# A change to a kernel

A Trainium2 kernel in raw Bass. Each change is traced through the code before it is run; then its result is given, and at the end why.

## The inputs

From the reference program:

~~~python
D_MODEL = 1024
BATCH = 1
SEQ = 512
DEPTH = 1
GRID_W = 64
CTX_LEN = 256
HEAD_DIM = 64
NA_WIDTH = D_MODEL // 2
NA_HEADS = NA_WIDTH // HEAD_DIM
NA_WIN_ROWS = 8
NA_WIN_COLS = 16
LRU_WIDTH = D_MODEL - NA_WIDTH
LRU_BLOCKS = 8
LRU_BLOCK = LRU_WIDTH // LRU_BLOCKS
CONV_W = 4
CONV_LEFT = (CONV_W - 1) // 2
LRU_C = 8.0
MIX_WIDTH = NA_WIDTH + LRU_WIDTH
IN_COLS = 3 * NA_WIDTH + 2 * LRU_WIDTH
SPLITS = (NA_WIDTH, 2 * NA_WIDTH, 3 * NA_WIDTH, 3 * NA_WIDTH + LRU_WIDTH)
N_EXPERTS = 16
N_GROUPS = 4
EXPERTS_PER_GROUP = N_EXPERTS // N_GROUPS
TOP_K = 2
EXPERT_FF = D_MODEL // 2
N_MOD = 6
ATTN_SCALE = HEAD_DIM ** -0.5
EPS = 1e-6
NEG_INF = -1e30
kernel_name = "hybrid_natten_rglru_groupmoe_dit"
~~~

The reference program's inputs, by name, type and shape:

~~~text
x: float32 [1, 512, 1024]
c: float32 [1, 1024]
ctx: float32 [1, 256, 1024]
c_ctx: float32 [1024]
w_mod: float32 [1, 1024, 6144]
b_mod: float32 [1, 6144]
norm_mix: float32 [1, 1024]
norm_ffn: float32 [1, 1024]
w_in: float32 [1, 1024, 2560]
w_out: float32 [1, 1024, 1024]
q_gain: float32 [1, 64]
k_gain: float32 [1, 64]
na_bias: float32 [1, 8, 15, 31]
conv_w: float32 [1, 4, 512]
conv_b: float32 [1, 512]
lru_w_r: float32 [1, 2, 8, 64, 64]
lru_b_r: float32 [1, 2, 512]
lru_w_i: float32 [1, 2, 8, 64, 64]
lru_b_i: float32 [1, 2, 512]
lru_lambda: float32 [1, 2, 512]
router_w: float32 [1024, 16]
router_b: float32 [16]
exp_w1: float32 [1, 16, 1024, 512]
exp_w3: float32 [1, 16, 1024, 512]
exp_w2: float32 [1, 16, 512, 1024]
~~~

## The kernel

This version passes the check below. Parts that the changes do not touch are left out, as marked.

~~~python
import concourse.bass as bass
from concourse import mybir
from contextlib import ExitStack
F32 = mybir.dt.float32
F32R = mybir.dt.float32r
I32 = mybir.dt.int32
U32 = mybir.dt.uint32
ALU = mybir.AluOpType
ACT = mybir.ActivationFunctionType
AX = mybir.AxisListType
P = 128
D = 1024
KD = D // P
T = 512
C = 256
NT = T // P
NC = C // P
GW = 64
GR = T // GW
# ... lines 20 to 22 left out
KW = 16
# ... lines 24 to 26 left out
NE = 16
NG = 4
EG = NE // NG
# ... lines 30 to 32 left out
KC = 2 * KW
# ... lines 34 to 39 left out
R = 32
CB = P // R
QD = D // CB
MAXT = 60
ORDER = [EG * (i % NG) + i // NG for i in range(NE)]
TRASH = T * CB
# ... lines 46 to 48 left out
C_BMOD, C_NMIX, C_NFFN, C_CW, C_CB, C_BR, C_BI, C_LAM, C_C, C_CC, C_QG, C_KG, NCOL = (
    0, 48, 56, 64, 80, 84, 92, 100, 108, 116, 124, 125, 126)
def build(nc, x, c, ctx_in, c_ctx, w_mod, b_mod, norm_mix, norm_ffn, w_in, w_out, q_gain, k_gain, na_bias,
# ... lines 52 to 59 left out
    with ctx:
        def sb(name, shape, dt=F32):
            return ctx.enter_context(nc.sbuf_tensor(name, shape, dt))
        def sem(name):
            return ctx.enter_context(nc.semaphore(name))
        def placed(name, words, shape):
            tensor = sb(name, shape)
            return tensor, nc.sbuf_base - 4 * words
        ring, ring_at = placed("ring", NSLOT * CH, [P, NSLOT, CH])
        pre, pre_at = placed("pre", 22560, [P, 22560])
        hx, hx_at = placed("hx", 6144, [P, 6144])
        mix, mix_at = placed("mix", 2 * MW * T, [P, 2 * MW, T])
        gax = sb("gax", [P, D])
        gfx = sb("gfx", [P, D])
        acct = sb("acct", [P, 512])
        ident = sb("ident", [P, P])
        ones = sb("ones", [P, P])
        col = sb("col", [P, NCOL])
        cs = sb("cs", [P, KD, 2])
        mod1 = sb("mod1", [P, 16, 2])
        a1 = sb("a1", [P, KD, 2])
        ab2 = sb("ab2", [P, 2, KD])
        lam = sb("lam", [P, 6, 8])
        half_b = sb("half_b", [P, 16])
        small = sb("small", [P, 64])
        rsum = sb("rsum", [P, 3, 32])
        mx = sb("mx", [P, 3, 4])
        rw = sb("rw", [P, KD, NE])
        rb = sb("rb", [P, NE])
        epsc = sb("epsc", [P, 1])
        pts = [acct[:, :], pre[:, 21504:21504 + 512]]
        xs = pre[:, 0:6144].rearrange("p (j d) -> p j d", j=NT + NC)
        bm = pre[:, 0:6144].rearrange("p (v h k) -> p v h k", v=3, h=H)
        qT = pre[:, 6144:8192].rearrange("p (m t) -> p m t", m=MW)
        kT = pre[:, 8192:11264].rearrange("p (m t) -> p m t", m=MW)
        V = pre[:, 11264:15872].rearrange("p (j d) -> p j d", j=9)
        bias_raw = pre[:, 11264:11264 + H * BROW].rearrange("p (h k) -> p h k", h=H)
        gate_w = pre[:, 13568:15616].rearrange("p (g n) -> p g n", g=16)
        uc = pre[:, 15872:15872 + MW * 772].rearrange("p (m t) -> p m t", m=MW)
        LT0 = 15872 + MW * 772
        l_t, l_i, l_q, l_a = (pre[:, LT0 + 772 * n:LT0 + 772 * n + UO] for n in range(4))
        l_h = pre[:, LT0 + 772 * 4:LT0 + 772 * 4 + T]
        rows = pre[0:NCOL, LT0:LT0 + P]
        hxT = hx[:, :].rearrange("p (k t) -> p k t", k=KD)
        x2 = hx[:, 0:4096].rearrange("p (j d) -> p j d", j=NT)
        prob = hx[:, 4096:6144].rearrange("p (b k) -> p b k", b=4)
# ... lines 106 to 109 left out
        mod_row = pre[:, 6144:8192]
        mod3_acc = pre[:, 15872:15872 + 1024].rearrange("p (s n) -> p s n", s=2)
        cs_cols = pre[:, 8192:9216].rearrange("p (k n) -> p k n", k=KD)
        hsum = sb("hsum", [P, 2, 2, H])
        ytmp = pre[:, 15872:15872 + 512]
        sq_out = pre[:, 20480:20480 + D]
        xn = pre[:, 8192:12288].rearrange("p (b d) -> p b d", b=NT)
        h2T = pre[:, 13312:15360].rearrange("p (b k t) -> p b k t", b=2, k=KD)
        rt = pre[:, 12288:14336]
        xg = [pre[:, 20480:20736], hx[:, 4608:4864]]
        xrow = hx[:, 4864:5120]
        xm = pre[:, 20736:20992]
        hsT = pre[:, 20992:21248]
        esil = pre[:, 21248:21376]
        eact = pre[:, 21376:21504]
        eT = pre[:, 21504:21632]
        ysb = [pre[:, 21632:21888], pre[:, 21888:22144]]
        gfx4 = pre[:, 22144:22400]
        tri = sb("tri", [P, P])
        tok_id = sb("tok_id", [P, NT], I32)
        tok_f = sb("tok_f", [P, NT])
# ... lines 131 to 142 stand in the diff
        cur_g = [nc.alloc_sbuf_tensor_at(f"cur_g{par}", [P, 1], I32, offset=hx_at + 4 * (4096 + 208 + 8 * par))
                 for par in range(2)]
        cur_s = [nc.alloc_sbuf_tensor_at(f"cur_s{par}", [P, 1], I32, offset=hx_at + 4 * (4096 + 192 + 8 * par))
                 for par in range(2)]
        lane4 = sb("lane4", [P, 1])
        pad_i = nc.alloc_sbuf_tensor_at("pad_i", [P, 64], I32, offset=hx_at + 4 * 4320)
        pad_row = hx[:, 4384:4384 + 64]
        plan = sb("plan", [1, 3 * NE], I32)
        gatew = sb("gatew", [P, 2, NT])
        B = [ctx.enter_context(nc.psum_tensor(f"bank{i}", [P, 512], F32)) for i in range(8)]
        names = """pool_step slots_turned vz tr_ev2 xn_out1 rows_in ident_s consts_ready cols_ps cols_ready cs_ready
            ssq_ready srt_ready xn_ready tr_ps tr_ev mod_ps mod_ev mod3_summed rows2_ps cs_wide
            hx_ready lam_ready u_ps u_ev conv_done g_ps g_ev macc red_ps red_ev gbc_ps gbc_ev
            gate_ps gate_a gate_i gate_t gate_q lru_free lru_done kq_ps kq_sq kq_ss kq_rt kq_ev kq_t
# ... lines 157 to 165 stand in the diff
         red_ps, red_ev, gbc_ps, gbc_ev, gate_ps, gate_a, gate_i, gate_t, gate_q, lru_free, lru_done,
# ... lines 167 to 175 stand in the diff
        psem = [sem(f"mod_piece{i}") for i in range(2)]
        wsem = [sem(f"chunk_in{i}") for i in range(NSLOT)]
        csem = [sem(f"expert_chunk{i}") for i in range(11)]
        def cols(w, n0, n=512):
            return w[:, n0:n0 + n].rearrange("(k p) n -> p k n", p=P)
        wm, wi, wo = w_mod[0], w_in[0], w_out[0]
        GB = (0, 1)
        YB = (2, 7)
        RB = (3, 5)
        VB = (3, 0, 4, 3, 4, 3)
# ... lines 186 to 206 left out
        PW = 256
# ... lines 208 to 210 left out
        homes = [pre[:, 4 * CH:5 * CH], ring[:, 3, :], ring[:, 1, :], pre[:, 0:CH], pre[:, CH:2 * CH], ring[:, 0, :],
                 ring[:, 2, :], mixf, pre[:, 2 * CH:3 * CH], hx[:, 0:CH], pre[:, 3 * CH:4 * CH]]
# ... lines 213 to 228 left out
        SB = ((0, 1), (3, 4))
# ... lines 230 to 232 left out
        def _(sp):
            for j in range(NT):
                sp.dma_start(xs[:, j, :], x_cols[QC * j:QC * (j + 1)]).then_inc(xsem[j], 16)
            for j in range(NC):
                sp.dma_start(xs[:, NT + j, :], ctx_in[0, P * j:P * (j + 1), :]).then_inc(xsem[NT + j], 16)
            for r0, n, src in param_rows[5:]:
                sp.dma_start(pre[r0:r0 + n, LT0:LT0 + P], src).then_inc(rows_in, 16)
            def pieces(n0, n1):
                for n in range(n0, n1):
                    if n < 2:
                        sp.wait_ge(mod3_summed, 1)
                    else:
                        sp.wait_ge(macc, n - 1)
                    sp.dma_start(piece(n), cols(wm, 2 * D + PW * n, PW)).then_inc(psem[n % 2], 16)
            for i, (name, src, s_, free) in enumerate(stream):
# ... lines 248 to 251 left out
                if free:
                    sp.wait_ge(*free)
                sp.dma_start(ring[:, s_, :].rearrange("p (k n) -> p k n", k=KD), src).then_inc(wsem[s_], 16)
            pieces(12, NP)
            def fetch(n):
                e, part = n // 3, n % 3
                if part < 2:
                    for w, src in enumerate((exp_w1, exp_w3)):
                        sp.dma_start(chunk13(e, part)[:, :, w, :], src[0, ORDER[e], 512 * part:512 * (part + 1), :].rearrange(
                            "(k p) n -> p k n", p=P)).then_inc(csem[n % NH], 16)
                else:
                    sp.dma_start(chunk2(e), exp_w2[0, ORDER[e]].rearrange("(k p) n -> p k n", p=P)).then_inc(csem[n % NH], 16)
            sp.wait_ge(lru_done, MW)
            fetch(0)
            sp.wait_ge(macc, NP)
            fetch(1)
            sp.wait_ge(v_ps, NT + NC)
            fetch(2)
            sp.wait_ge(sc_max, 2 * NPAIR)
            sp.wait_ge(sc_ps, 2 * NPAIR)
            fetch(3)
            fetch(4)
            sp.wait_ge(y_ps, 2 * NT)
            for n in range(5, 8):
                fetch(n)
            sp.wait_ge(xn_out, 8 * NT + 16)
            sp.wait_ge(xn_out1, 8 * NT + 16)
            sp.wait_ge(h2_ps, 2 * NT)
            fetch(8)
            sp.wait_ge(acc_in, 16 * NT + 32)
            fetch(9)
            sp.wait_ge(slots_turned, 1)
            fetch(10)
            sp.wait_ge(plan_in, 1)
            for n in range(NH, 3 * NE):
                e, part = (n - NH) // 3, (n - NH) % 3
                if part == 0 or n == NH:
                    after = sp.value_load(plan[0:1, NE + ORDER[e + 1]:NE + ORDER[e + 1] + 1], min_val=2, max_val=MAXT)
                sp.wait_ge(yt_ps if part == 2 else h_ps, after)
                fetch(n)
            half = sp.value_load(plan[0:1, 3 * NE - 1:3 * NE], min_val=NE - 2, max_val=MAXT // 2 - 2)
            added = sp.snap(16 * half + 32)
            for par in range(2):
                sp.wait_ge(y_in[par], added)
            for j in range(NT):
                sp.dma_start(out_cols[QC * j:QC * (j + 1)],
                             acc_dram[T * j:T * (j + 1), :].rearrange("(c r q) n -> c r (q n)", r=GR, q=CB)).then_inc(
                                 fin_out, 16)
            sp.wait_ge(fin_out, 16 * NT)
        @block.gpsimd
        def _(pool):
            g = nc.gpsimd
            link_n = [0]
            def link(ins):
                link_n[0] += 1
                ins.then_inc(pch, 1)
                pool.wait_ge(pch, link_n[0])
            link(g.memset(ident[:], 0.0))
            g.affine_select(out=ident[:], in_=ident[:], compare_op=ALU.not_equal, fill=1.0, base=0,
                            pattern=[[-1, P]], channel_multiplier=1).then_inc(ident_s, 1)
            g.memset(ones[:], 1.0).then_inc(consts_ready, 1)
            g.memset(epsc[:], EPS).then_inc(consts_ready, 1)
# ... lines 314 to 323 stand in the diff
            pool.wait_ge(gw_z, 3)
            g.dma_start(gax[0:1, :], b_mod[0:1, 2 * D:3 * D]).then_inc(misc_in, 16)
            g.dma_start(gfx[0:1, :], b_mod[0:1, 5 * D:6 * D]).then_inc(misc_in, 16)
            for d in range(2):
                for gi, w in enumerate((lru_w_r, lru_w_i)):
                    for q in range(2):
                        g.dma_start(pre[HD * q:HD * (q + 1), 13568:15616].rearrange(
                            "p (d g m n) -> p d g m n", d=2, g=2, m=MW)[:, d, gi, :, HD * q:HD * (q + 1)],
                            w[0, d].rearrange("(m q) k n -> q k m n", q=2)[q]).then_inc(gw_in, 16)
            tz = table.rearrange("(a b) -> a b", a=1)
# ... lines 334 to 341 left out
            g.dma_start(rw[:], router_w.rearrange("(k p) e -> p k e", p=P)).then_inc(rw_in, 16)
            g.dma_start(rb[:],
                        bass.AP(tensor=router_b.tensor, offset=0, ap=[[0, P], [1, NE]])).then_inc(rw_in, 16)
            pool.wait_ge(tab_in, 48)
            for h in range(H):
                g.dma_start(bias_raw[:, h, :], bass.AP(tensor=table.tensor, offset=PAD - QC + TR * TC * h,
# ... lines 348 to 350 left out
            for v, q0 in enumerate((0, QC, GW - QC)):
                k0 = (KCOL0[0], KCOL0[1], KCOL0[3])[v]
                off = QC + k0 - q0
                def view(h, j0, j1):
                    a = bias_raw[:, h, BROW - 1 - off - j0:BROW - off - j0]
                    return bass.AP(tensor=a.tensor, offset=a.offset, ap=[list(a.ap[0]), [-TC, GR], [-1, j1 - j0]])
                for h in range(H):
                    dst = bm[:, v, h, :].rearrange("p (j r) -> p r j", r=GR)
                    if v == 0:
                        link(g.affine_select(out=dst, in_=view(h, 0, KC), compare_op=ALU.is_ge, fill=NEG,
                                             base=GR * (KW // 2) + GR - 1, pattern=[[0, GR], [GR, KC]],
                                             channel_multiplier=-1))
                        link(g.affine_select(out=dst[:, :, KW:KC], in_=dst[:, :, KW:KC], compare_op=ALU.is_ge,
                                             fill=NEG, base=GR * (KW // 2 - 1) - GR * KW,
                                             pattern=[[0, GR], [-GR, KC - KW]], channel_multiplier=1))
                    elif v == 1:
                        link(g.affine_select(out=dst, in_=view(h, 0, KC), compare_op=ALU.is_ge, fill=NEG,
                                             base=GR - 1, pattern=[[0, GR], [GR, KC]], channel_multiplier=-1))
                        link(g.affine_select(out=dst, in_=dst, compare_op=ALU.is_ge, fill=NEG,
                                             base=GR * (KW - 1), pattern=[[0, GR], [-GR, KC]],
                                             channel_multiplier=1))
                    else:
                        link(g.affine_select(out=dst, in_=view(h, 0, KC), compare_op=ALU.is_ge, fill=NEG,
                                             base=GR * (KW + KW // 2 - 1), pattern=[[0, GR], [-GR, KC]],
                                             channel_multiplier=1))
                        link(g.affine_select(out=dst[:, :, 0:KW], in_=dst[:, :, 0:KW], compare_op=ALU.is_ge,
                                             fill=NEG, base=-GR * (KW // 2) + GR - 1,
                                             pattern=[[0, GR], [GR, KW]], channel_multiplier=-1))
# ... lines 379 to 386 left out
            for j in range(NT):
                pool.wait_ge(xn2_ready, j + 1)
                g.dma_start(xn_dram[T * j:T * (j + 1), :].rearrange("(p q) n -> p (q n)", q=CB),
                            xn[:, j, :]).then_inc((xn_out, xn_out1)[j % 2], 16)
            for z in range(2):
                g.dma_start(xn_dram[TRASH + P * z:TRASH + P * (z + 1), :], xn[:, 0, 0:QD]).then_inc(
                    (xn_out, xn_out1)[z], 16)
            pool.wait_ge(x2_ready, 2 * NT)
            for j in range(NT):
                g.dma_start(acc_dram[T * j:T * (j + 1), :].rearrange("(p q) n -> p (q n)", q=CB),
# ... lines 397 to 402 stand in the diff
            g.tensor_tensor(pad_row, pad_row, lane4[:].to_broadcast([P, 64]), ALU.subtract).then_inc(pad_ready, 1)
            def gather(index, par):
                g.indirect_dma_start(out=xg[par], out_offset=None, in_=xn_dram, in_offset=bass.IndirectOffsetOnAxis(
                    ap=index.bitcast(U32), axis=0)).then_inc(xg_in[par], 16)
            def scatter(par):
                g.indirect_dma_start(out=acc_dram, out_offset=bass.IndirectOffsetOnAxis(
                    ap=cur_s[par][:].bitcast(U32), axis=0), in_=ysb[par], in_offset=None,
                    compute_op=ALU.add).then_inc(y_in[par], 16)
            pool.wait_ge(xn_out, 8 * NT + 16)
            pool.wait_ge(xn_out1, 8 * NT + 16)
            pool.wait_ge(acc_in, 16 * NT + 32)
            pool.wait_ge(slots_turned, 1)
            gather(slot_tok[:, 0:1], 0)
            gather(slot_tok[:, 1:2], 1)
            for n in (2, 3):
                pool.wait_ge(xr_ready, n - 1)
                gather(slot_tok[:, n:n + 1], n % 2)
            pool.wait_ge(plan_in, 1)
            half = pool.value_load(plan[0:1, 3 * NE - 1:3 * NE], min_val=NE - 2, max_val=MAXT // 2 - 2)
            def fetch_rows(h, par):
                indexed = pool.snap(2 * h + par - 3)
                pool.wait_ge(cur_g_ready, indexed)
                pool.sem_inc(pool_step, 1)
                gather(cur_g[par][:], par)
            def store_rows(h, par):
                indexed, scaled, stored = (pool.snap(n) for n in (2 * h + par + 1, 2 * h + par + 2, 16 * h))
                pool.wait_ge(cur_s_ready, indexed)
                pool.wait_ge(y_ev, scaled)
# ... lines 431 to 433 left out
            for u in range(2):
                pool.wait_ge(cur_g_ready, u + 1)
                gather(cur_g[u][:], u)
                pool.wait_ge(cur_s_ready, u + 1)
                pool.wait_ge(y_ev, u + 2)
# ... lines 439 to 447 left out
        def _(act):
            a = nc.scalar
            for r0, n, src in param_rows[:5]:
                act.dma_start(pre[r0:r0 + n, LT0:LT0 + P], src).then_inc(rows_in, 16)
            for r0, src in ((C_QG, q_gain), (C_KG, k_gain)):
                for q in range(2):
                    act.dma_start(pre[r0:r0 + 1, LT0 + HD * q:LT0 + HD * (q + 1)], src).then_inc(rows_in, 16)
# ... lines 455 to 457 left out
            for j in range(NT + NC):
# ... lines 459 to 461 left out
                a.activation(hx[:, 0:D], xs[:, j, :], ACT.Square, accum_out=small[:, j:j + 1]).then_inc(ssq_ready, 1)
# ... lines 463 to 546 left out
            def probs(p, z):
                i, b = 2 * p + z, 2 * (p % 2) + z
                bank = SB[p % 2][z]
# ... lines 550 to 592 left out
            a.activation(rt[:, 0:NT * NE], B[0][:, 0:NT * NE], ACT.Sigmoid).then_inc(aff_ready, 1)
            a.activation(esil[:, 0:1], epsc[:], ACT.Silu).then_inc(sil_warm, 1)
            def gate_half(n):
                act.wait_ge(h_ps, n + 1)
                a.activation(esil, H_[:, 0:P], ACT.Silu).then_inc(sil_ready, 1)
            def turned(n):
                act.wait_ge(t2_ps, n + 1)
                a.activation(eT, T_[:, 0:P], ACT.Copy).then_inc(t2_ev, 1)
            def next_rows(h, par):
                act.wait_ge(xg_in[par], 16 * h + 16)
                if not isinstance(h, int) or h + par:
                    act.wait_ge(t_ps, 2 * h + par)
                a.activation(xrow, xg[par], ACT.Copy).then_inc(xr_ready, 1)
            def gather_index(h, par):
                act.wait_ge(xg_in[par], 16 * h)
                act.wait_ge(xr_ready, 2 * h + par - 1)
                a.activation(cur_g[par][:], slot_tok[:, bass.ds(2 * h + par, 1)], ACT.Copy).then_inc(cur_g_ready, 1)
            def scatter_index(h, par):
                if not isinstance(h, int) or h:
                    act.wait_ge(y_in[par], 16 * h)
                a.activation(cur_s[par][:], slot_tok[:, bass.ds(2 * h + par, 1)], ACT.Copy).then_inc(cur_s_ready, 1)
            act.wait_ge(sil_warm, 1)
            act.wait_ge(slots_turned, 1)
            next_rows(0, 0)
            act.wait_ge(plan_in, 1)
            half = act.value_load(plan[0:1, 3 * NE - 1:3 * NE], min_val=NE - 2, max_val=MAXT // 2 - 2)
            next_rows(0, 1)
            def activation(gt):
                if not isinstance(gt, int) or gt:
                    act.wait_ge(act_ready, gt)
                gate_half(gt)
                if not isinstance(gt, int) or gt:
                    act.wait_ge(yt_ps, gt)
# ... lines 626 to 656 left out
        def _(dve):
            v = nc.vector
            link_n = [0]
            def link(ins):
                link_n[0] += 1
                ins.then_inc(dch, 1)
                dve.wait_ge(dch, link_n[0])
            for q in range(CB):
                v.memset(lane4[R * q:R * (q + 1), :], float(q - CB)).then_inc(lane_set, 1)
# ... lines 666 to 675 left out
            v.tensor_copy(cs_cols.rearrange("p k (s n) -> p (k s) n", s=2),
                          cs[:].rearrange("p k s -> p (k s)").unsqueeze(2).to_broadcast([P, 2 * KD, HD])).then_inc(
# ... lines 678 to 726 left out
            def mod_piece(n):
# ... lines 728 to 730 left out
                if n == 0:
                    dve.wait_ge(misc_in, 32)
                    dve.wait_ge(cs_ready, 1)
                if quarter in (0, 3):
                    dst = (gax if quarter == 0 else gfx)[:, PW * (n % 4):PW * (n % 4 + 1)]
                else:
                    dst = acct[:, PW * (n % 2):PW * (n % 2 + 1)]
# ... lines 738 to 763 left out
            def reduced(n):
                dve.wait_ge(red_ps, n + 1)
                dst = ab2[:, 1 - n // 2, 4 * (n % 2):4 * (n % 2 + 1)]
                jc = C_BMOD + 3 * KD + 4 * n
                v.tensor_tensor(dst, B[7][:, 0:4], col[:, jc:jc + 4], ALU.add).then_inc(red_ev, 1)
            def kq_evac(i):
                dve.wait_ge(kq_t, i + 1)
                j, dst, gain = (i, kT, col[:, C_KG:C_KG + 1]) if i < NT + NC else (i - NT - NC, qT, small[:, 30:31])
# ... lines 772 to 777 left out
            def kq_norm(i):
# ... lines 779 to 783 left out
                v.tensor_tensor(knat[:, b, :].rearrange("p (h d) -> p h d", h=H),
                                B[3 + b][:, :].rearrange("p (h d) -> p h d", h=H),
                                hsum[:, b, 1, :].unsqueeze(2).to_broadcast([P, H, HD]), ALU.mult).then_inc(kq_ev, 1)
# ... lines 787 to 837 left out
            def broadcast_row(i):
                dst = (gax, gfx)[i // 2]
                dve.wait_ge(gbc_ps, i + 1)
                v.tensor_copy(dst[:, 512 * (i % 2):512 * (i % 2 + 1)], B[GB[i]][:, :]).then_inc(gbc_ev, 1)
# ... lines 842 to 846 left out
            def score(p, z):
                t, m = p // MW, p % MW
                b = 2 * (p % 2) + z
                bank = SB[p % 2][z]
# ... lines 851 to 856 left out
                link(v.tensor_tensor(prob[:, b, 0:256], B[bank][:, 0:256], bm[:, var, 2 * m + z, :], ALU.add))
                link(v.tensor_reduce(mx[:, 0, b:b + 1], prob[:, b, 0:256], AX.X, ALU.max))
                link(v.tensor_reduce(mx[:, 1, b:b + 1], B[bank][:, 256:512], AX.X, ALU.max))
                v.tensor_scalar(mx[:, 2, b:b + 1], mx[:, 0, b:b + 1], mx[:, 1, b:b + 1], -1.0, ALU.max,
                                ALU.mult).then_inc(sc_max, 1)
            def prob_norm(p):
# ... lines 863 to 865 left out
                link(v.reciprocal(rsum[:, 2, sl], rsum[:, 2, sl]))
# ... lines 867 to 899 left out
            link(v.reciprocal(small[:, 24:27], small[:, 24:27]))
# ... lines 901 to 906 left out
            link(v.reciprocal(small[:, 27:28], small[:, 27:28]))
            normalise(3)
            NTE = NT * NE
            aff = rt[:, 0:NTE].rearrange("p (j e) -> p j e", j=NT)
            def rv(n, w=NE):
                return rt[:, 64 * n:64 * n + NT * w].rearrange("p (j e) -> p j e", j=NT)
            def bc(a2, w):
                return a2.to_broadcast([P, NT, w])
            sel, oh1, oh2, tmp, tmp2, rev16, rev4 = (rv(n) for n in range(1, 8))
            gs, gm, gmask = rv(9, NG), rv(10, NG), rv(11, NG)
            hi, lo, hi2 = rv(12, 8), rv(13, 8), rv(14, 8)
            m1 = rt[:, 960:960 + NT].unsqueeze(2)
            m2 = rt[:, 968:968 + NT].unsqueeze(2)
            upto, ntile, basev, halves_n = (counts[:, n, :] for n in range(4))
            wk = [rt[:, 1100 + 8 * n:1100 + 8 * n + 2 * NT].rearrange("p (k j) -> p k j", k=2) for n in range(4)]
            for e in range(NE):
                ins = v.memset(rev16[:, :, e:e + 1], float(NE - e))
            link(ins)
# ... lines 925 to 930 stand in the diff
                link(v.tensor_tensor(dst, src, bc(m1, w), ALU.is_equal))
                link(v.tensor_tensor(dst, dst, rev, ALU.mult))
                link(v.tensor_reduce(m2, dst, AX.X, ALU.max))
                link(v.tensor_tensor(dst, rev, bc(m2, w), ALU.is_equal))
            dve.wait_ge(aff_ready, 1)
            dve.wait_ge(rw_in, 32)
            link(v.tensor_tensor(sel, aff, rb[:].unsqueeze(1).to_broadcast([P, NT, NE]), ALU.add))
            s4 = sel.rearrange("p j (g e) -> p (j g) e", e=EG)
            hv, lv, h2v = (z.rearrange("p j (g e) -> p (j g) e", e=2) for z in (hi, lo, hi2))
            link(v.tensor_tensor(hv, s4[:, :, 0:2], s4[:, :, 2:4], ALU.max))
# ... lines 941 to 947 left out
            link(v.tensor_tensor(gmf, g1, g2, ALU.max))
            link(v.tensor_tensor(gsf, gsf, gmf, ALU.add))
            first_max(gs, rev4[:, :, 0:NG], gmask, NG)
            gmb = gmask.rearrange("p j g -> p (j g)").unsqueeze(2).to_broadcast([P, NT * NG, EG])
            t4 = tmp.rearrange("p j (g e) -> p (j g) e", e=EG)
            t24 = tmp2.rearrange("p j (g e) -> p (j g) e", e=EG)
            link(v.tensor_tensor(t4, s4, gmb, ALU.mult))
            link(v.tensor_scalar(gmask, gmask, 1.0, -NEG, ALU.subtract, ALU.mult))
            link(v.tensor_tensor(t24, t4, gmb, ALU.add))
# ... lines 957 to 1013 stand in the diff
            link(v.tensor_scalar(half, half, -ROUND / R, -2.0, ALU.add, ALU.add))
            link(v.scalar_tensor_tensor(out=end, in0=half, scalar=2.0, in1=end, op0=ALU.mult, op1=ALU.subtract))
# ... lines 1016 to 1029 stand in the diff
                return ab2[:, n, :].rearrange("p (c k) -> p k c", k=2).unsqueeze(3).to_broadcast([P, 2, CB, R])
            def quads(ap):
                return ap.rearrange("p (k c t) -> p k c t", k=2, c=CB)
            def rows_ready(n):
                dve.wait_ge(t_ps, n + 1)
                v.tensor_tensor(quads(xm), quads(X_[:, 0:QD]), wide(0), ALU.mult).then_inc(xm_ready, 1)
                dve.wait_ge(xm_ready, n + 1)
                v.tensor_tensor(quads(hsT), quads(xm), wide(1), ALU.add).then_inc(hs_ready, 1)
            def gated(n):
                dve.wait_ge(sil_ready, n + 1)
                v.tensor_tensor(eact, esil, H_[:, P:2 * P], ALU.mult).then_inc(act_ready, 1)
            def scaled(h, par):
                if not isinstance(h, int) or h:
                    dve.wait_ge(y_in[par], 16 * h)
                dve.wait_ge(yt_ps, 2 * h + par + 1)
                v.scalar_tensor_tensor(out=ysb[par], in0=Y_[:, 0:QD], scalar=gate_tab[:, bass.ds(2 * h + par, 1)],
                                       in1=gfx4, op0=ALU.mult, op1=ALU.mult).then_inc(y_ev, 1)
            dve.sem_inc(t2_ev, 1)
            dve.sem_inc(y_ev, 1)
            rows_ready(0)
            dve.wait_ge(plan_in, 1)
            dve.wait_ge(gf_ev, 1)
            half = dve.value_load(plan[0:1, 3 * NE - 1:3 * NE], min_val=NE - 2, max_val=MAXT // 2 - 2)
            def tile_step(gt):
                dve.wait_ge(t2_ps, gt)
# ... lines 1055 to 1071 left out
        def _(pe):
            te = nc.tensor
            pe.wait_ge(rows_in, 16 * 14)
            pe.wait_ge(ident_s, 1)
            te.transpose(B[7][:, 0:NCOL], rows, ident[0:NCOL, 0:NCOL]).then_inc(cols_ps, 1)
            def modulation(n):
# ... lines 1078 to 1081 left out
                for k in range(KD):
                    ins = te.matmul(B[6 + n % 2][:, :], cs_cols[:, k, :], slot[:, k, :], start=(k == 0),
# ... lines 1084 to 1089 left out
            for k in range(KD):
# ... lines 1091 to 1093 left out
                for j in range(NT):
                    ins = te.transpose(B[(2 * k) % 6][:, P * j:P * (j + 1)], xs[:, j, P * k:P * (k + 1)], ident[:])
                ins.then_inc(tr_ps, 1)
                for j in range(NC):
                    ins = te.transpose(B[(2 * k + 1) % 6][:, P * j:P * (j + 1)], xs[:, NT + j, P * k:P * (k + 1)],
# ... lines 1099 to 1104 left out
            for n in range(12, 2 * KD):
                for c2 in range(2):
                    te.matmul(B[7][:, 2 * n + c2:2 * n + c2 + 1], mod3_acc[:, c2, P * (n - 12):P * (n - 11)],
                              ones[:, 0:1], start=True, stop=True)
            pe.wait_ge(mod_ev, 3)
            for n in range(12):
                ins = te.matmul(B[7][:, 2 * n:2 * n + 2], mod_row[:, P * n:P * (n + 1)], ident[:, 0:P:HD],
                                start=True, stop=True)
            ins.then_inc(rows2_ps, 1)
            def project(slot, m, bank, done, lo=0, n=T):
                for k in range(KD):
                    if m == 0 and done is u_ps:
                        pe.wait_ge(hx_ready, 2 * k + (1 if lo == 0 else 2))
                    ins = te.matmul(B[bank][:, 0:n], slot[:, k, P * m:P * (m + 1)], hxT[:, k, lo:lo + n],
                                    start=(k == 0), stop=(k == KD - 1))
                ins.then_inc(done, 1)
            def reduce_mod(n):
# ... lines 1122 to 1124 left out
                for q in range(4):
                    ins = te.matmul(B[7][:, q:q + 1], acct[:, P * q:P * (q + 1)], ones[:, 0:1], start=True, stop=True)
# ... lines 1127 to 1144 left out
            def gates(n):
# ... lines 1146 to 1153 left out
                te.matmul(B[0][:, :], wr, uc[:, m, XO:XO + T], start=True, stop=True)
                te.matmul(B[1][:, :], wi_, uc[:, m, XO:XO + T], start=True, stop=True)
                te.matmul(B[2][:, 0:C], wr, uc[:, m, 0:C], start=True, stop=True)
                te.matmul(B[2][:, C:2 * C], wi_, uc[:, m, 0:C], start=True, stop=True).then_inc(gate_ps, 1)
# ... lines 1158 to 1209 left out
            def scores(p):
# ... lines 1211 to 1215 left out
                for c0, k0, k1 in ((0, GR * KCOL0[t], GR * (KCOL0[t] + KC)), (256, T, T + C)):
                    for z in range(2):
                        o = HD * z
                        ins = te.matmul(B[SB[p % 2][z]][:, c0:c0 + 256], qT[o:o + HD, m, P * t:P * (t + 1)],
# ... lines 1220 to 1222 left out
            def turn_probs(p, z):
# ... lines 1224 to 1227 left out
                for q in range(4):
                    ins = te.transpose(B[5][:, P * q:P * (q + 1)], prob[:, b, P * q:P * (q + 1)], ident[:])
                ins.then_inc(pt_ps, 1)
            def values(p):
# ... lines 1232 to 1238 left out
                for q in range(4):
                    for z in range(2):
                        ins = te.matmul(B[6][HD * z:HD * (z + 1), P * m:P * (m + 1)],
# ... lines 1242 to 1245 left out
            def project_out(n):
# ... lines 1247 to 1256 left out
                ins = te.matmul(B[YB[hf]][:, :], mix[:, k, P * j:P * (j + 1)], out_at[hf][0][:, k, :], start=(k == MW),
# ... lines 1258 to 1271 left out
            def router(j):
# ... lines 1273 to 1278 left out
                for k in range(KD):
                    ins = te.transpose(B[RB[j % 2] + k // 4][:, P * (k % 4):P * (k % 4 + 1)],
# ... lines 1281 to 1283 left out
            def logits(j):
                if j == 0:
                    pe.wait_ge(rw_in, 32)
                for k in range(KD):
                    pe.wait_ge(h2_ev, KD * j + k + 1)
                    ins = te.matmul(B[0][:, NE * j:NE * (j + 1)], h2T[:, j % 2, k, :], rw[:, k, :],
# ... lines 1290 to 1294 left out
                project_out(n)
            logits(0)
            router(2)
            logits(1)
            router(3)
            logits(2)
            logits(3)
            pe.wait_ge(macc, NP)
            pe.wait_ge(x2_ready, 2 * NT)
            for q in range(CB):
# ... lines 1305 to 1321 stand in the diff
                    if first and k % 4 == 0:
                        pe.wait_ge(csem[(3 * e + k // 4) % NH], landed_at[3 * e + k // 4])
                    w = chunk13(e, k // 4)
                    at = P * (k % 2) + R * (k // 2)
                    for q in range(CB):
                        ins = te.matmul(H_[R * q:R * (q + 1), 0:2 * P].rearrange("p (w n) -> p w n", w=2),
                                        hsT[:, at:at + R], w[:, k % 4, :, P * q:P * (q + 1)], start=(k == 0),
                                        stop=(k == KD - 1))
                ins.then_inc(h_ps, 1)
            def turn_rows(n):
                pe.wait_ge(xr_ready, n + 1)
                for z in range(2):
                    ins = te.transpose(X_[:, P * z:P * (z + 1)], xrow[:, P * z:P * (z + 1)], ident[:])
                ins.then_inc(t_ps, 1)
            def turn_act(n):
                pe.wait_ge(act_ready, n + 1)
                te.transpose(T_[:, 0:P], eact, ident[:]).then_inc(t2_ps, 1)
            def rows_out(n1, e):
                pe.wait_ge(t2_ev, n1 + 1)
                pe.wait_ge(y_ev, n1)
                pe.wait_ge(csem[(3 * e + 2) % NH], landed_at[3 * e + 2])
                w = chunk2(e)
                for c in range(4):
                    for q in range(CB):
                        ins = te.matmul(Y_[R * q:R * (q + 1), 0:QD], eT[:, R * c:R * (c + 1)],
                                        w[:, c, QD * q:QD * (q + 1)], start=(c == 0), stop=(c == 3))
                ins.then_inc(yt_ps, 1)
            turn_rows(0)
            pe.wait_ge(plan_in, 1)
            pe.wait_ge(t2_ev, 1)
            pe.wait_ge(gf_ev, 1)
            for e in range(NE):
                tiles = pe.value_load(plan[0:1, e:e + 1], min_val=1, max_val=MAXT)
                base = pe.value_load(plan[0:1, NE + ORDER[e]:NE + ORDER[e] + 1], min_val=0, max_val=MAXT) if e else 0
                products(base, e, True)
                turn_rows(base + 1)
                if e:
                    rows_out(base, e - 1)
                turn_act(base)
                with pe.Fori(1, tiles) as t:
                    gt = base + t
# ... lines 1363 to 1366 left out
            total = pe.value_load(plan[0:1, 3 * NE - 1:3 * NE], min_val=NE - 2, max_val=MAXT // 2 - 2) * 2 + 4
# ... lines 1368 to 1386 left out
~~~

## The check

Each version is built for the chip and then run in the instruction-level simulator with its race detector on. The run must end, and the outputs must be finite and agree with the reference within bounds. A version can fail by a data race, a semaphore race, a deadlock, NaN or inf, wrong values, a read of memory that it has not written, or a refusal by the build. The simulator fills memory that was never written with NaN and refuses most reads of bytes that still belong to an earlier tile.

## Change 1, to the kernel above

~~~diff
--- before.py
+++ after.py
@@ -131,12 +131,14 @@
         tile_n, row_n = sb("tile_n", [P, 2, NT]), sb("row_n", [P, 2, NT])
         cnt_id = sb("cnt_id", [P, P], I32)[:]
         sel_m = rt[:, 256:256 + NT * NE]
-        before = rt[:, 1200:1200 + (NT + 1) * NE]
-        oh_row = h2T[:, 1, 0:2, :].rearrange("p k t -> p (k t)").rearrange("p (n r) -> p n r", r=R)
-        oh_tile = pre[:, 14592:14592 + 8 * MAXT].rearrange("p (b n) -> p b n", b=8)
-        oh_val = pre[:, 15424:15424 + 16 * MAXT].rearrange("p (b n) -> p b n", b=8)
+        before = rt[:, 1200:1200 + NT * NE]
+        row_tok = pre[:, 13568:13568 + 2 * NT * P].rearrange("p (n r) -> p n r", r=P)
+        oh_tile = pre[:, 15616:15616 + 8 * MAXT].rearrange("p (b n) -> p b n", b=8)
+        row_gate = pre[:, 14592:14592 + 2 * NT * P].rearrange("p (n r) -> p n r", r=P)
         counts = sb("counts", [P, 4, NE])
-        cnt_row = sb("cnt_row", [P, P])
+        cnt_row = sb("cnt_row", [P, 64])
+        lane_i = nc.alloc_sbuf_tensor_at("lane_i", [P, P], I32, offset=hx_at + 4 * 5120)
+        lane_row = hx[:, 5248:5248 + P]
         slot_tok = nc.alloc_sbuf_tensor_at("slot_tok", [P, 64], I32, offset=hx_at + 4 * 4096)
         gate_tab = hx[:, 4160:4160 + MAXT]
         idx_f = hx[:, 4224:4224 + MAXT]
@@ -157,9 +159,9 @@
             kq_done v_ps v_ev vodd_in tab_z tab_in raw_in bm_ready sc_ps sc_max prob_ready prob_done
             pt_ps pt_ev o_ps ot_ev xr_in y_ps x2_ready sq2 rt2 xn2_ready h2_ps h2_ev lg_ps aff_ready
             dch ach pch gw_z gw_in rank_m oh_ready oh_used rank_ps plan_in xn_out tok_ready t_ps
-            sil_ready act_ready t2_ps t2_ev fin_out misc_in rw_in h_ps xm_ready
-            hs_ready yt_ps y_ev cur_g_ready cur_s_ready acc_in gf_ps gf_ev lane_set sil_warm
-            pad_ready xr_ready""".split()
+            sil_ready act_ready t2_ps t2_ev fin_out misc_in rw_in h_ps xm_ready hs_ready yt_ps y_ev
+            cur_g_ready cur_s_ready acc_in gf_ps gf_ev lane_set sil_warm pad_ready xr_ready
+            pick_ready total_ps row_ready lanes_ready""".split()
         (pool_step, slots_turned, vz, tr_ev2, xn_out1, rows_in, ident_s, consts_ready, cols_ps,
          cols_ready, cs_ready, ssq_ready, srt_ready, xn_ready, tr_ps, tr_ev, mod_ps, mod_ev,
          mod3_summed, rows2_ps, cs_wide, hx_ready, lam_ready, u_ps, u_ev, conv_done, g_ps, g_ev, macc,
@@ -167,9 +169,10 @@
          kq_ps, kq_sq, kq_ss, kq_rt, kq_ev, kq_t, kq_done, v_ps, v_ev, vodd_in, tab_z, tab_in, raw_in,
          bm_ready, sc_ps, sc_max, prob_ready, prob_done, pt_ps, pt_ev, o_ps, ot_ev, xr_in, y_ps,
          x2_ready, sq2, rt2, xn2_ready, h2_ps, h2_ev, lg_ps, aff_ready, dch, ach, pch, gw_z, gw_in,
-         rank_m, oh_ready, oh_used, rank_ps, plan_in, xn_out, tok_ready, t_ps,
-         sil_ready, act_ready, t2_ps, t2_ev, fin_out, misc_in, rw_in, h_ps, xm_ready, hs_ready, yt_ps,
-         y_ev, cur_g_ready, cur_s_ready, acc_in, gf_ps, gf_ev, lane_set, sil_warm, pad_ready, xr_ready) = [sem(n) for n in names]
+         rank_m, oh_ready, oh_used, rank_ps, plan_in, xn_out, tok_ready, t_ps, sil_ready, act_ready,
+         t2_ps, t2_ev, fin_out, misc_in, rw_in, h_ps, xm_ready, hs_ready, yt_ps, y_ev, cur_g_ready,
+         cur_s_ready, acc_in, gf_ps, gf_ev, lane_set, sil_warm, pad_ready, xr_ready, pick_ready,
+         total_ps, row_ready, lanes_ready) = [sem(n) for n in names]
         xg_in = [sem(f"rows_in{par}") for par in range(2)]
         y_in = [sem(f"sums_in{par}") for par in range(2)]
         xsem = [sem(f"x_in{j}") for j in range(NT + NC)]
@@ -314,10 +317,10 @@
             link(g.memset(tri[:], 1.0))
             g.affine_select(out=tri[:], in_=tri[:], compare_op=ALU.is_gt, fill=0.0, base=0,
                             pattern=[[1, P]], channel_multiplier=-1).then_inc(consts_ready, 1)
-            link(g.iota(tok_id[:], [[P, NT]], base=1, channel_multiplier=1))
+            link(g.iota(tok_id[:], [[CB * P, NT]], base=CB, channel_multiplier=CB))
             link(g.tensor_copy(tok_f[:], tok_id[:]))
             link(g.iota(cnt_id, [[1, P]], base=0, channel_multiplier=0))
-            g.tensor_copy(cnt_row[:], cnt_id).then_inc(tok_ready, 1)
+            g.tensor_copy(cnt_row[:], cnt_id[:, 0:64]).then_inc(tok_ready, 1)
             g.memset(gax[:], 0.0).then_inc(gw_z, 1)
             g.memset(gfx[:], 0.0).then_inc(gw_z, 1)
             g.memset(pre[:, 13568:15616], 0.0).then_inc(gw_z, 1)
@@ -397,6 +400,8 @@
                             x2[:, j, :]).then_inc(acc_in, 16)
             for z in range(2):
                 g.dma_start(acc_dram[TRASH + P * z:TRASH + P * (z + 1), :], x2[:, 0, 0:QD]).then_inc(acc_in, 16)
+            link(g.iota(lane_i[:], [[0, CB], [1, R]], base=0, channel_multiplier=0))
+            g.tensor_copy(lane_row, lane_i[:]).then_inc(lanes_ready, 1)
             link(g.iota(pad_i[:], [[0, 32], [P, 2]], base=TRASH, channel_multiplier=1))
             link(g.tensor_copy(pad_row, pad_i[:]))
             pool.wait_ge(lane_set, CB)
@@ -925,6 +930,7 @@
             for e in range(NG):
                 ins = v.memset(rev4[:, :, e:e + 1], float(NG - e))
             link(ins)
+            v.memset(before[:, 0:NE], 0.0)
             link(v.memset(halves_n, 0.0))
             def first_max(src, rev, dst, w):
                 link(v.tensor_reduce(m1, src, AX.X, ALU.max))
@@ -957,57 +963,62 @@
             first_max(tmp2, rev16, oh1, NE)
             link(v.scalar_tensor_tensor(out=tmp2, in0=oh1, scalar=2.0 * NEG, in1=tmp2, op0=ALU.mult, op1=ALU.add))
             first_max(tmp2, rev16, oh2, NE)
-            link(v.tensor_tensor(tmp, oh1, oh2, ALU.add))
+            v.tensor_tensor(tmp, oh1, oh2, ALU.add).then_inc(pick_ready, 1)
+            dve.wait_ge(pick_ready, 1)
             bf = before.rearrange("p (j e) -> p j e", e=NE)
-            link(v.memset(bf[:, 0, :], 0.0))
-            for j in range(NT):
+            for j in range(NT - 1):
                 ins = v.tensor_tensor(bf[:, j + 1, :], bf[:, j, :], tmp[:, j, :], ALU.add)
-                if j < NT - 1:
+                if j < NT - 2:
                     link(ins)
             ins.then_inc(rank_m, 1)
             oh_both = rt[:, 2 * NTE:4 * NTE].rearrange("p (k j e) -> p k j e", k=2, j=NT)
             picked = rt[:, 5 * NTE:7 * NTE].rearrange("p (k j e) -> p k j e", k=2, j=NT)
             def both(a, w):
                 return a.unsqueeze(1).to_broadcast([P, 2, NT, w])
-            link(v.tensor_tensor(picked, oh_both, both(aff, NE), ALU.mult))
-            link(v.tensor_reduce(wk[0], picked, AX.X, ALU.add))
-            link(v.tensor_tensor(wk[2][:, 0, :], wk[0][:, 0, :], wk[0][:, 1, :], ALU.add))
-            link(v.reciprocal(wk[2][:, 0, :], wk[2][:, 0, :]))
-            link(v.tensor_tensor(gatew[:], wk[0], wk[2][:, 0:1, :].to_broadcast([P, 2, NT]), ALU.mult))
-            dve.wait_ge(rank_ps, 1)
+            dve.wait_ge(total_ps, 1)
             link(v.tensor_scalar(ntile.rearrange("p (m g) -> p m g", g=NG),
-                                 B[1][:, NTE:NTE + NE].rearrange("p (g m) -> p m g", g=NG), float(R + 1), R / 2 - 0.5,
+                                 B[2][:, 0:NE].rearrange("p (g m) -> p m g", g=NG), float(R + 1), R / 2 - 0.5,
                                  ALU.max, ALU.add))
             link(v.tensor_scalar(ntile, ntile, ROUND, None, ALU.add))
             link(v.tensor_scalar(ntile, ntile, -ROUND, 1.0 / R, ALU.add, ALU.mult))
             link(v.tensor_tensor_scan(upto, ones[:, 0:NE], ntile, 0.0, ALU.mult, ALU.add))
             link(v.tensor_tensor(basev.rearrange("p (g m) -> p m g", g=NG), upto.rearrange("p (m g) -> p m g", g=NG),
                                  ntile.rearrange("p (m g) -> p m g", g=NG), ALU.subtract))
+            link(v.tensor_tensor(picked, oh_both, both(basev.unsqueeze(1).to_broadcast([P, NT, NE]), NE), ALU.mult))
+            link(v.tensor_reduce(wk[1], picked, AX.X, ALU.add))
+            dve.wait_ge(rank_ps, 1)
             link(v.tensor_tensor(picked, oh_both, both(B[1][:, 0:NTE].rearrange("p (j e) -> p j e", j=NT), NE),
                                  ALU.mult))
             link(v.tensor_reduce(wk[0], picked, AX.X, ALU.add))
-            link(v.tensor_tensor(picked, oh_both, both(basev.unsqueeze(1).to_broadcast([P, NT, NE]), NE), ALU.mult))
-            link(v.tensor_reduce(wk[1], picked, AX.X, ALU.add))
             link(v.tensor_scalar(wk[2], wk[0], 0.5 - R / 2, ROUND, ALU.add, ALU.add))
             link(v.tensor_scalar(wk[2], wk[2], -ROUND, None, ALU.add))
+            v.tensor_tensor(row_n[:], wk[0], wk[2], ALU.subtract)
             link(v.scalar_tensor_tensor(out=tile_n[:], in0=wk[2], scalar=1.0 / R, in1=wk[1], op0=ALU.mult,
                                         op1=ALU.add))
-            link(v.tensor_tensor(row_n[:], wk[0], wk[2], ALU.subtract))
             dve.wait_ge(tok_ready, 1)
-            tile_f, row_f = (a[:].rearrange("p k j -> p (k j)") for a in (tile_n, row_n))
-            def match(dst, numbers, n0, n1, w):
-                return v.tensor_tensor(dst[:, n0:n1, :], cnt_row[:, 0:w].unsqueeze(1).to_broadcast([P, n1 - n0, w]),
-                                       numbers[:, n0:n1].unsqueeze(2).to_broadcast([P, n1 - n0, w]), ALU.is_equal)
-            link(match(oh_tile, tile_f, 0, 2 * NT, MAXT))
-            v.tensor_tensor(oh_val[:, :, 0:MAXT].rearrange("p (k j) n -> p k j n", k=2),
-                            oh_tile.rearrange("p (k j) n -> p k j n", k=2),
-                            both(tok_f[:].unsqueeze(2).to_broadcast([P, NT, MAXT]), MAXT),
-                            ALU.mult).then_inc(oh_ready, 1)
-            v.tensor_tensor(oh_val[:, :, MAXT:2 * MAXT], oh_tile,
-                            gatew[:].rearrange("p k j -> p (k j)").unsqueeze(2).to_broadcast([P, 2 * NT, MAXT]),
-                            ALU.mult).then_inc(oh_ready, 1)
-            match(oh_row, row_f, 0, 2 * NT, R).then_inc(oh_ready, 1)
+            dve.wait_ge(lanes_ready, 1)
+            v.tensor_tensor(oh_tile, cnt_row[:, 0:MAXT].unsqueeze(1).to_broadcast([P, 2 * NT, MAXT]),
+                            tile_n[:].rearrange("p k j -> p (k j)").unsqueeze(2).to_broadcast([P, 2 * NT, MAXT]),
+                            ALU.is_equal).then_inc(oh_ready, 1)
+            for n in range(2 * NT):
+                v.tensor_scalar(row_tok[:, n, :], lane_row, row_n[:, n // NT, n % NT:n % NT + 1],
+                                tok_f[:, n % NT:n % NT + 1], ALU.is_equal, ALU.mult).then_inc(row_ready, 1)
+            link(v.tensor_tensor(picked, oh_both, both(aff, NE), ALU.mult))
+            link(v.tensor_reduce(wk[0], picked, AX.X, ALU.add))
+            link(v.tensor_tensor(wk[2][:, 0, :], wk[0][:, 0, :], wk[0][:, 1, :], ALU.add))
+            link(v.reciprocal(wk[2][:, 0, :], wk[2][:, 0, :]))
+            link(v.tensor_tensor(gatew[:], wk[0], wk[2][:, 0:1, :].to_broadcast([P, 2, NT]), ALU.mult))
+            for n in range(2 * NT):
+                v.tensor_scalar(row_gate[:, n, :], lane_row, row_n[:, n // NT, n % NT:n % NT + 1],
+                                gatew[:, n // NT, n % NT:n % NT + 1], ALU.is_equal, ALU.mult).then_inc(row_ready, 1)
             link(v.memset(slot_tok[:, MAXT:64], 0))
+            dve.wait_ge(oh_used, 1)
+            found = B[6][:, 0:MAXT]
+            dve.wait_ge(pad_ready, 1)
+            link(v.scalar_tensor_tensor(out=idx_f, in0=found, scalar=0.0, in1=pad_row[:, 0:MAXT], op0=ALU.is_equal,
+                                        op1=ALU.mult))
+            v.scalar_tensor_tensor(out=slot_tok[:, 0:MAXT], in0=found, scalar=lane4[:], in1=idx_f, op0=ALU.add,
+                                   op1=ALU.add).then_inc(slots_turned, 1)
             end, half = (a[:, NE - 1:NE] for a in (upto, halves_n))
             link(v.tensor_scalar(half, end, 0.5, 0.25, ALU.mult, ALU.add))
             link(v.tensor_scalar(half, half, ROUND / R, None, ALU.add))
@@ -1016,14 +1027,8 @@
             link(v.scalar_tensor_tensor(out=ntile[:, NE - 1:NE], in0=end, scalar=4.0, in1=ntile[:, NE - 1:NE],
                                         op0=ALU.add, op1=ALU.add))
             v.tensor_copy(plan[0:1, :], counts[0:1, 1:4, :].rearrange("p a e -> p (a e)")).then_inc(plan_in, 1)
-            dve.wait_ge(oh_used, 1)
-            found = B[6][:, 0:MAXT]
-            dve.wait_ge(pad_ready, 1)
-            link(v.scalar_tensor_tensor(out=idx_f, in0=found, scalar=0.0, in1=pad_row[:, 0:MAXT], op0=ALU.is_equal,
-                                        op1=ALU.mult))
-            link(v.scalar_tensor_tensor(out=idx_f, in0=found, scalar=float(CB), in1=idx_f, op0=ALU.mult, op1=ALU.add))
-            v.tensor_scalar(slot_tok[:, 0:MAXT], idx_f, lane4[:], None, ALU.add).then_inc(slots_turned, 1)
-            link(v.tensor_copy(gate_tab, B[6][:, MAXT:2 * MAXT]))
+            dve.wait_ge(oh_used, 2)
+            link(v.tensor_copy(gate_tab, B[3][:, 0:MAXT]))
             dve.wait_ge(gf_ps, 1)
             v.tensor_copy(gfx4, B[7][:, 0:QD]).then_inc(gf_ev, 1)
             def wide(n):
@@ -1305,17 +1310,20 @@
                 ins = te.matmul(B[7][R * q:R * (q + 1), 0:QD], ones[:, 0:R], gfx[:, QD * q:QD * (q + 1)], start=True,
                                 stop=True)
             ins.then_inc(gf_ps, 1)
+            pe.wait_ge(pick_ready, 1)
+            for j in range(NT):
+                ins = te.matmul(B[2][:, 0:NE], ones[:], sel_m[:, NE * j:NE * (j + 1)], start=(j == 0), stop=(j == NT - 1))
+            ins.then_inc(total_ps, 1)
             pe.wait_ge(rank_m, 1)
             te.matmul(B[1][:, 0:NT * NE], tri[:], sel_m, start=True, stop=False)
-            te.matmul(B[1][:, 0:NT * NE], ones[:], before[:, 0:NT * NE], start=False, stop=True)
-            te.matmul(B[1][:, NT * NE:(NT + 1) * NE], ones[:], before[:, NT * NE:(NT + 1) * NE], start=True,
-                      stop=True).then_inc(rank_ps, 1)
-            pe.wait_ge(oh_ready, 3)
-            for n in range(2 * NT):
-                for q in range(CB):
-                    ins = te.matmul(B[6][R * q:R * (q + 1), 0:2 * MAXT], oh_row[:, n, :], oh_val[:, n, :],
-                                    start=(n == 0), stop=(n == 2 * NT - 1))
-            ins.then_inc(oh_used, 1)
+            te.matmul(B[1][:, 0:NT * NE], ones[:], before, start=False, stop=True).then_inc(rank_ps, 1)
+            pe.wait_ge(oh_ready, 1)
+            for bank, matched in ((6, row_tok), (3, row_gate)):
+                for n in range(2 * NT):
+                    pe.wait_ge(row_ready, 2 * NT * (bank == 3) + n + 1)
+                    ins = te.matmul(B[bank][:, 0:MAXT], matched[:, n, :], oh_tile[:, n, :], start=(n == 0),
+                                    stop=(n == 2 * NT - 1))
+                ins.then_inc(oh_used, 1)
             def products(n, e, first):
                 pe.wait_ge(hs_ready, n + 1)
                 for k in range(KD):
~~~

### Trace

1. Hunks in order.
- Aliases: `before` shrinks to 64 columns. `row_tok` is pre 13568:14592, `row_gate` pre 14592:15616, `oh_tile` pre 15616:16096. `cnt_row` is 64 wide. `lane_i` and `lane_row` are hx 5120:5248 and 5248:5376.
- Semaphores: `pick_ready`, `total_ps`, `row_ready`, `lanes_ready` are added to both lists.
- Pool prologue: `tok_id` is pre-scaled by CB.
- Pool, after the acc_dram stores: an iota and a copy make `lane_row`.
- Vector: a memset of `before[:, 0:NE]` is hoisted.
- Vector plan: totals come from bank 2, ranks from bank 1, row matches are separate, the gate work is moved late, and `slots_turned` now precedes `plan_in` and `oh_used` 2.
- PE: totals go to B[2], tokens to B[6], gates to B[3]; `oh_used` is incremented twice.

2. Are the token numbers right? `tok_f` is 4·(128j + p + 1): 4 for token 0, 2048 for token 511. One match per slot gives `found` = 4(tok+1). `lane4` on quadrant q is q−4, so the sum is 4·tok + q, as the old `found*CB + lane4` gave. An empty slot has found = 0, so `idx_f` is `pad_row`, from which `lane4` was already subtracted, and the result is the pad row. The values agree.

3. Does `lane_row` match the output partitions? Pattern `[[0, CB], [1, R]]` gives 0..31 four times. Output partition 32q + r therefore matches row r, which replaces the four quadrant matmuls by one of 128 columns. The shapes are `matched[:, n, :]` 128×128, `oh_tile[:, n, :]` 128×60 and output 128×60, inside one bank.

4. Totals and ranks: old block NT of `before` was the sum of `tmp` over all j. The new bank-2 group sums `sel_m` over j = 0..3 under `ones`, start at j = 0 and stop at j = 3, which is the same number. The `before` loop now runs j = 0, 1, 2; links follow j = 0 and 1, and `rank_m` is on j = 2. Four blocks are filled, block 0 by the early memset. That memset has many linked operations behind it before j = 0 reads it. `tmp` is closed by `dve.wait_ge(pick_ready, 1)`.

5. Bank reuse: B[2] served `YB`; PE has passed `pe.wait_ge(x2_ready, 2 * NT)`, so the residual reads of it are over as far as the printed lines show. B[3] served `RB`; the `h2_ev` waits in `logits` cover its evacuation. The banks behind `H_`, `X_`, `T_`, `Y_` are left out, so a clash of `X_` with B[3], which vector reads after `oh_used` 2, cannot be decided.

6. Counts on `row_ready`: eight token writes bring 1..8, eight gate writes 9..16. For bank 6 PE waits 1..8, for bank 3 it waits 8+1..16. `oh_ready` reaches 1 and PE waits for 1. `oh_used` goes 1, then 2. Does a cycle arise? Vector waits for `oh_used` 1 after all sixteen row writes, and PE needs only the first eight for it. `lanes_ready` comes from pool after `acc_in` issues, which need `x2_ready` only. `pad_ready` follows on pool, before its `slots_turned` wait. No cycle appears.

7. Are first writes into the new homes safe? `row_tok` and `row_gate` overlay h2T (13312:15360), last read by PE in `logits(3)`. Vector waits `aff_ready`, which follows the sigmoid over all 64 logits columns of B[0]. rt ends at 14336 and overlaps `row_tok` 13568:14336, which is rt columns 1280:2048. `before` is rt 1200:1456, so columns 1280:1456 are shared. Is `before` read before `row_tok` is written? Vector passes `rank_ps` 1 first, and that increment sits on the matmul reading `before`. `wk` ends at rt 1132, outside. This overlap closes.

8. `oh_tile` at 15616:16096 overlaps `ytmp` 15872:16384, vector scratch whose use ended with `x2_ready` in the vector's earlier code. `lane_i` and `lane_row` lie in the prob range (4096:6144); pool has waited `x2_ready` 2·NT, which is after attention. `xrow` ends at 5120, so nothing printed touches them later.

9. Who uses these bytes next? `homes[10]` is `pre[:, 3 * CH:4 * CH]`. `ring[:, s_, :]` splits into KD = 8 by 512, so CH = 4096 and the home is pre 12288:16384. It contains all of `row_gate` (14592:15616) and `oh_tile` (15616:16096). The sync queue does `sp.wait_ge(slots_turned, 1)` then `fetch(10)`, which is e = 3, part 1. The body of `chunk13` is left out, but the fetch gates fit `homes` in order: `fetch(8)` waits for `xn_out` with pre 8192:12288 (`xn`), `fetch(9)` for `acc_in` with hx 0:4096 (`x2`), and `fetch(10)` for the end of the routing scratch.

10. What does `slots_turned` prove now? Before the change, its single `oh_used` was on the last matmul of everything, tokens and gates together, so every read of the scratch was over. Now vector waits `oh_used` 1, which sits on the last matmul of the bank-6 group:
`for bank, matched in ((6, row_tok), (3, row_gate))`.
After that PE still issues eight matmuls reading `row_gate[:, n, :]` and `oh_tile[:, n, :]`. Vector needs only two operations, `idx_f` and `slot_tok`, to raise `slots_turned`.

11. Does any other wait order the gate matmuls before `fetch(10)`? Sync's earlier waits (`acc_in`, `h2_ps`, `xn_out`, `y_ps`) all concern older work. `oh_used` 2 is awaited by vector only, after `slots_turned` and `plan_in`. The `plan_in` wait on sync comes after `fetch(10)`. So the chain is PE bank-6 group, vector, sync, DMA write; the bank-3 reads hang beside it. The Trainium skill's page on the big picture says engines run in parallel and synchronize only through semaphores. The roughly 2 µs of DMA latency may hide the overlap in time, but it orders nothing.

12. Other consumers of the early `slots_turned`: pool gathers read `slot_tok`, written by the incrementing instruction itself, with columns 60:64 linked before. The activation queue's `next_rows(0, 0)` touches xg and `xrow`, not the scratch. `plan` is read only after `plan_in`. `gate_tab` (hx 4160) is read by vector itself in `scaled`, after its linked copy. These stay ordered.

13. Weighing: numbers, counts and operand shapes hold. The one fault found is the unordered pair of the expert chunk DMA into pre 12288:16384 and the PE reads of `row_gate` and `oh_tile` for B[3]. It is missing an edge on every schedule, so a race detector working on ordering should report it. Were the timing lucky and only values compared, the gates could still come out right. The remaining doubt is the unseen `chunk13` and the banks of step 5. The forecast is a data race in SBUF.

Verdict before the run: it fails with a data race (chance of passing: 8 in 100).

### Result

The version failed with a data race.

~~~text
RaceCondition: Single-core race (core 0)
WRITE(pre) without proper synchronization with prior op READ(pre) which is PE instruction #841, but this WRITE is only synchronized with PE instructions through #807.
Prior Instruction I-4065 :  PE Matmult wait:S[h2_ev]>=18 out=[dt.float32@bank0_set+32:[[512, 128], [1, 16]]] in=[dt.float32@rw_set+16:[[128, 128], [1, 16]], dt.float32@pre_set+13440:[[22560, 128], [1, 128]]] start_tensor_calc=False stop_tensor_calc=False tile_size=(128, 128) tile_position=(0, 0) 
Current Instruction I-2713 : DVE Memset wait:S[dch]>=351 out=[dt.float32@pre_set+13488:[[22560, 128], [1, 16]]] mode=Const constant=0 
~~~

## Trying a fix

The message pairs vector's memset I-2713, writing `pre` 13488:13504, with PE's logits matmul I-4065 (#841), reading `pre` 13440:13568; the memset is ordered after PE only through #807. `rt` starts at 12288, so `before[:, 0:NE]` at its column 1200 is 13488. The read is `h2T[:, 0, 1, :]`, and output column 32 makes it `logits(2)`. The change hoisted this memset above `dve.wait_ge(aff_ready, 1)`; the removed memset stood behind that wait. This repair places it after the wait and before a linked operation preceding `bf` block 0's first read. Putting it just after the two waits does both. Steps 9 to 11 found a second pair: `fetch(10)` against the bank-3 matmuls. It needs `oh_used` 2 on sync as well as `slots_turned`.

~~~diff
--- before.py
+++ after.py
@@ -285,4 +285,5 @@
             fetch(9)
             sp.wait_ge(slots_turned, 1)
+            sp.wait_ge(oh_used, 2)
             fetch(10)
             sp.wait_ge(plan_in, 1)
@@ -931,5 +932,4 @@
                 ins = v.memset(rev4[:, :, e:e + 1], float(NG - e))
             link(ins)
-            v.memset(before[:, 0:NE], 0.0)
             link(v.memset(halves_n, 0.0))
             def first_max(src, rev, dst, w):
@@ -941,4 +941,5 @@
             dve.wait_ge(aff_ready, 1)
             dve.wait_ge(rw_in, 32)
+            v.memset(before[:, 0:NE], 0.0)
             link(v.tensor_tensor(sel, aff, rb[:].unsqueeze(1).to_broadcast([P, NT, NE]), ALU.add))
             s4 = sel.rearrange("p j (g e) -> p (j g) e", e=EG)
~~~

`aff_ready` likely follows every logits read, and the next `link` closes the moved memset before `bf` reads it. No count changes. The added sync wait orders `fetch(10)` after the last gate matmul, which needs only `row_ready` 16 and no later fetch, so no cycle arises. Vector's uses of that scratch end before `slots_turned`. The remaining risk is the left-out bank of `X_`, should `turn_rows(0)` meet vector's read of B[3]. A pass is likely. Chance of passing: 84 in 100.

The patched version passed the check.

In this run the simulator reported no race and no deadlock, and the outputs agreed within bounds; the patched version was not run on a chip. It cures the reported fault and gives up only the memset's early place and the early start of `fetch(10)`. The sync hunk was not tested alone and rests on the left-out `chunk13`. "It needs `oh_used` 2 on sync as well as `slots_turned`" is false: PE waits `row_ready` 16 before that count, so `oh_used` 2 alone covers vector's scratch work too.

## Why change 1 failed

The deciding rule, in the Trainium skill's big-picture page, is that engines are ordered only by semaphores; vector's own `dch` orders nothing against PE. Before the change `aff_ready`, raised by the sigmoid over all 64 logit columns, protected this address. A chip may be harmed: zeros could replace 16 of the 128 values per partition (columns 48:64 of that slice) before PE reads them (not run).

The trace in hindsight. Right outcome, wrong cause first: steps 9 to 11 named `fetch(10)` against the bank-3 reads, and the message names another pair. That second fault is likely real, but no run reported it or tested its hunk alone, and `chunk13` is left out.

Step 7 has a gap and a false number: "Vector waits `aff_ready`" does not cover the memset, which is issued earlier, and "This overlap closes" tested `before` only against `row_tok`, not against `h2T`. Its "`before` is rt 1200:1456, so columns 1280:1456 are shared" is false: `before` has 64 columns, rt 1200:1264 (pre 13488:13552), and ends short of `row_tok` at 13568, so the two share nothing. Step 4 looked only at the memset's later reader, and step 13's "The one fault found" omitted this one. Step 6's "need `x2_ready` only" is wrong: the pool queue also passes `xn2_ready` waits; its conclusion stands. Step 5 rests on left-out bank names; the patched version's pass leaves no fault reported there.

To carry over. When an initialising write is hoisted above a wait, compute its address and check every buffer overlaid there for reads and writes that only the skipped wait ordered.
